# A change to a kernel

A Trainium2 kernel in Tile. Each change is traced through the code before it is run; then its result is given, and at the end why.

## The inputs

From the reference program:

~~~python
D_MODEL = 1024
BATCH = 1
SEQ = 1024
DEPTH = 2
HEAD_DIM = 64
N_MIXERS = 2
A_Q_HEADS = 16
A_KV_HEADS = 4
A_HALF_WINDOW = 128
B_GROUPS = ((128, 1), (512, 4), (2048, 16))
B_Q_HEADS = 8
B_KV_HEADS = 2
D_FF = -(-8 * D_MODEL // (3 * 256)) * 256
A_QKV = (A_Q_HEADS + 2 * A_KV_HEADS) * HEAD_DIM
B_QKV = len(B_GROUPS) * (B_Q_HEADS + 2 * B_KV_HEADS) * HEAD_DIM
A_OUT = A_Q_HEADS * HEAD_DIM
B_OUT = B_Q_HEADS * HEAD_DIM
N_A_LAYERS = (DEPTH + 1) // 2
N_B_LAYERS = DEPTH // 2
RMS_EPS = 1e-6
NEG = -1e30
kernel_name = "hybrid_window_dilated_alibi_encoder"
_drawn_inputs = setup_inputs
def setup_inputs(seed: int = 0) -> dict:
    key = jax.random.key(seed)
    ks = jax.random.split(key, 16)
    D = D_MODEL
    nrm = lambda k, shape, scale: jax.random.normal(k, shape, jnp.float32) * scale
    return {
        "x": nrm(ks[0], (BATCH, SEQ, D), 1.0),
        "c": nrm(ks[1], (BATCH, D), 1.0),
        "ada_w": nrm(ks[2], (DEPTH, D, 6 * D), 0.5 * D ** -0.5),
        "ada_b": nrm(ks[3], (DEPTH, 6 * D), 0.1),
        "norm_mix": 1.0 + nrm(ks[4], (DEPTH, D), 0.05),
        "norm_ffn": 1.0 + nrm(ks[5], (DEPTH, D), 0.05),
        "ffn_w_in": nrm(ks[6], (DEPTH, D, 2 * D_FF), D ** -0.5),
        "ffn_w_out": nrm(ks[7], (DEPTH, D_FF, D), D_FF ** -0.5),
        "a_w_in": nrm(ks[8], (N_A_LAYERS, D, A_QKV), D ** -0.5),
        "a_w_out": nrm(ks[9], (N_A_LAYERS, A_OUT, D), A_OUT ** -0.5),
        "a_sink": nrm(ks[10], (N_A_LAYERS, A_Q_HEADS), 0.5),
        "b_w_in": nrm(ks[11], (N_B_LAYERS, D, B_QKV), D ** -0.5),
        "b_w_out": nrm(ks[12], (N_B_LAYERS, B_OUT, D), B_OUT ** -0.5),
        "final_norm": 1.0 + nrm(ks[13], (D,), 0.05),
    }
def setup_inputs(seed=0):
    import zlib
    import numpy as np
    out = dict(_drawn_inputs(seed))
    spreads = {}
    factors = {'norm_mix': 5.23, 'a_sink': 64.0}
    for name, (base, spread) in spreads.items():
        noise = np.random.default_rng([zlib.crc32(name.encode()), seed]).standard_normal(out[name].shape)
        drawn = base * np.exp(spread * noise) if base else spread * noise
        out[name] = jnp.asarray(drawn.astype(out[name].dtype))
    for name, factor in factors.items():
        out[name] = (out[name] * factor).astype(out[name].dtype)
    return out
~~~

## The kernel

This version passes the check below. Parts that the changes do not touch are left out, as marked.

~~~python
from collections import deque
from contextlib import ExitStack
import concourse.bass as bass
import concourse.tile as tile
from concourse import mybir
F = mybir.dt.float32
R = mybir.dt.float32r
I32 = mybir.dt.int32
AF = mybir.ActivationFunctionType
ALU = mybir.AluOpType
AX = mybir.AxisListType
P = 128
D = 1024
KT = D // P
T = 1024
HT = 512
NF = 22
# ... lines 18 to 20 left out
SLOPE_A = [2.0 ** (-8.0 * k / 16) for k in range(1, 17)]
SLOPE_B = [2.0 ** (-8.0 * k / 24) for k in range(1, 25)]
# ... lines 23 to 25 left out
V_NM, V_NF, V_FN, V_C, V_AB = 0, 16, 32, 40, 48
V_W = 144
N_FIRST = 6
FIRST_D = ((0, 1), (1, 1), (2, 2), (4, 2), (6, 2))
def f32(ap):
    return ap.bitcast(F)
def halves(t):
    return slice(t * HT, (t + 1) * HT)
def head_rows(par):
    return slice(64 * par, 64 * par + 64), slice(64 - 64 * par, 128 - 64 * par)
class Trunk:
    def __init__(self, ctx, tc, a, out, layers=(0, 1)):
        self.tc, self.nc, self.a, self.out, self.layers = tc, tc.nc, a, out, layers
        self.ctx = ctx
        self.w_low = self.nc.gpsimd
        self.t2 = 3
        self.plan, self.ready = deque(), deque()
    def sb(self, name):
        return self.tc.tile_pool(name=name, bufs=1, reuse_waits="tile")
    def psum(self, name):
        return self.tc.tile_pool(name=name, bufs=1, space=bass.MemoryType.PSUM, reuse_waits="tile")
    def setup(self):
        nc, ctx, a = self.nc, self.ctx, self.a
# ... lines 49 to 54 stand in the diff
        self.vec = c.tile([P, V_W], F, name="vec")
        self.ones = c.tile([P, P], F, name="ones")
        self.cond = c.tile([P, KT], F, name="cond")
        self.mod = c.tile([P, 2, 48], F, name="mod")
        self.gain = c.tile([P, 2, 2, KT], F, name="gain")
        self.sink = c.tile([P, 2, 16], F, name="sink")
# ... lines 61 to 63 left out
        nc.scalar.activation(self.cond, self.vec[:, V_C:V_C + KT], AF.Silu)
# ... lines 65 to 69 left out
    def ada_columns(self, layer, acc, tr, pool, cols):
# ... lines 71 to 75 left out
        ps = self.psn.tile([P, HT], F, name="ps_n", tag="n")
# ... lines 77 to 79 left out
        bias = self.vec[:, V_AB + 48 * layer:V_AB + 48 * layer + 48]
# ... lines 81 to 85 left out
    def ada_steps(self, layer, chunks, pool, bufs=2):
        nc = self.nc
        for c in chunks:
            acc = pool.tile([P, D], F, name="ada_acc", tag="ada_acc", bufs=1)
            for k in range(KT):
                w = pool.tile([P, D], F, name="ada_w", tag="ada_w", bufs=bufs)
                nc.sync.dma_start(w, self.a["ada_w"][layer, k * P:(k + 1) * P, c * D:(c + 1) * D])
                s = self.cond[:, k:k + 1]
                if k == 0:
                    nc.vector.tensor_scalar(acc, w, s, None, op0=ALU.mult)
                else:
                    nc.vector.scalar_tensor_tensor(acc, w, s, acc, op0=ALU.mult, op1=ALU.add)
                yield
            tr = pool.tile([P, D], F, name="ada_t", tag="ada_w", bufs=bufs)
            self.ada_columns(layer, acc, tr, pool, slice(8 * c, 8 * c + 8))
            if c in (1, 4):
                self.ada_gain(layer, c // 3, 0, KT)
            yield
    def split_w(self, w, raw):
        self.nc.scalar.activation(w[:, 0], raw, AF.Copy)
        self.w_low.tensor_tensor(w[:, 1], raw, f32(w[:, 0]), op=ALU.subtract)
    def load_w(self, src, w):
        pool, n = self.raw[0]
        self.raw.rotate(1)
        raw = pool.tile([P, D], F, name="raw", tag="raw", bufs=n)
# ... lines 111 to 113 left out
    def fetch(self):
        key = self.plan.popleft()
        src = self.a[key[0]][key[1:]]
        self.ready.append((key, self.load_w(src, self.main.tile([P, 2, D], R, name="w", tag="w", bufs=2))))
# ... lines 118 to 123 left out
    def new_ssq(self, pool):
        return pool.tile([P, HT], F, name="ssq", tag="ssq", bufs=1)
    def square(self, x, k, ssq, pool):
        nc = self.nc
        if k == 0:
            nc.scalar.activation(ssq, x, AF.Square)
        else:
            sq = pool.tile([P, HT], F, name="sq", tag="t2", bufs=self.t2)
            nc.scalar.activation(sq, x, AF.Square)
            nc.vector.tensor_tensor(ssq, ssq, sq, op=ALU.add)
    def rms(self, ssq, pool):
        nc = self.nc
        ps = self.psn.tile([P, HT], F, name="ps_n", tag="n")
        for j in range(4):
            nc.tensor.matmul(ps[:, j:j + 1], lhsT=ssq[:, j * P:(j + 1) * P], rhs=self.ones[:, 0:1], start=True, stop=True)
        st = self.main.tile([P, 3, 4], F, name="st", tag="nst", bufs=2)
        v, y, t = st[:, 0], st[:, 1], st[:, 2]
        nc.scalar.activation(v, ps[:, 0:4], AF.Copy, bias=EPS, scale=1.0 / D)
        nc.gpsimd.tensor_scalar(y.bitcast(I32), v.bitcast(I32), -0.5, float(0x5F3759DF), op0=ALU.mult, op1=ALU.add)
        for _ in range(3):
            nc.gpsimd.tensor_tensor(t, y, y, op=ALU.mult)
            nc.gpsimd.tensor_tensor(t, t, v, op=ALU.mult)
            nc.gpsimd.tensor_scalar(t, t, -0.5, 1.5, op0=ALU.mult, op1=ALU.add)
            nc.gpsimd.tensor_tensor(y, y, t, op=ALU.mult)
        dg = pool.tile([P, HT], F, name="dg", tag="t2", bufs=self.t2)
        for j in range(4):
            nc.vector.tensor_scalar(dg[:, j * P:(j + 1) * P], self.ident, y[:, j:j + 1], None, op0=ALU.mult)
        rb = self.psn.tile([P, HT], F, name="ps_n", tag="n")
        nc.tensor.matmul(rb, lhsT=self.ones, rhs=dg, start=True, stop=True)
        return rb
    def htile(self, shape, dtype=R):
        return self.main.tile([P] + shape, dtype, name="h", tag="h", bufs=8)
    def modulate(self, x, k, rb, layer, j, pool, h):
        nc = self.nc
        sh = self.mod[:, layer, 24 * j + k:24 * j + k + 1]
        t = pool.tile([P, HT], F, name="ht", tag="t2", bufs=self.t2)
        nc.vector.scalar_tensor_tensor(t, x, self.gain[:, layer, j, k:k + 1], rb, op0=ALU.mult, op1=ALU.mult)
        nc.scalar.activation(h[0], t, AF.Identity, bias=sh)
        nc.vector.scalar_tensor_tensor(h[1], t, sh, f32(h[0]), op0=ALU.add, op1=ALU.subtract)
    def new_h(self):
        out = []
        for _ in range(KT // 2):
# ... lines 166 to 176 stand in the diff
        mm(ps, lhsT=w[0], rhs=x[0], start=first, stop=False)
        mm(ps, lhsT=w[0], rhs=x[1], start=False, stop=False)
        mm(ps, lhsT=w[1], rhs=x[0], start=False, stop=last)
    def project(self, ps, w, h, n=KT):
        wv = w.rearrange("p s (k f) -> p s k f", f=P)
# ... lines 182 to 209 stand in the diff
        act = self.act_tiles(f)[0]
        s = self.pool.tile([P, HT], F, name="silu", tag="t2", bufs=self.t2)
        nc.scalar.activation(s, gate, AF.Silu)
        u = self.pool.tile([P, HT], F, name="u", tag="t2", bufs=self.t2)
        nc.vector.tensor_tensor(u, s, up, op=ALU.mult)
        nc.scalar.activation(act[:, 0, halves(t)], u, AF.Copy)
        nc.vector.tensor_tensor(act[:, 1, halves(t)], u, f32(act[:, 0, halves(t)]), op=ALU.subtract)
    def up(self, f, ts=(0, 1)):
        pss = {}
        for gu in range(2):
            w = self.weight("ffn_w_in", self.layer, f, gu)
            for t in ts:
                pss[gu, t] = ps = self.bank()
                self.project(ps, w, self.hf[t])
                self.step()
        for t in ts:
            self.swiglu(f, t, pss[0, t], pss[1, t])
        if 1 in ts:
            self.load_w(self.a["ffn_w_out"][self.layer, f * P:(f + 1) * P, :], self.act_tiles(f)[1])
    def down(self, fs, finish=None):
        for t in range(2):
            ssq = self.new_ssq(self.pool) if finish else None
            for d in range(KT):
                dd = slice(d * P, (d + 1) * P)
                ps = self.bank()
                for f in fs:
                    act, wo = self.acts[f]
                    self.acc3(ps, (wo[:, 0, dd], wo[:, 1, dd]), (act[:, 0, halves(t)], act[:, 1, halves(t)]), f == fs[0], f == fs[-1])
                self.residual(self.xs[t][d], ps, self.layer, 5, d)
                if finish:
# ... lines 240 to 247 stand in the diff
        prev = None
        for blk in blocks:
            for i, f in enumerate(blk):
                self.up(f, (1,) if f < early else (0, 1))
# ... lines 252 to 255 left out
    def probs(self, psp, att, qs, kh, kl, rows, lo, hi, bias, sink, n, l, width, bufs):
        nc = self.nc
        pt = [att.tile([P, width], F, name="p", tag="p", bufs=bufs) for _ in range(4)]
        for g in range(4):
            ps = psp.tile([P, HT], F, name="ps_s", tag="s", bufs=2)
            nc.tensor.matmul(ps[:, lo:hi], lhsT=qs[g], rhs=kh, start=True, stop=False)
            nc.tensor.matmul(ps[:, lo:hi], lhsT=qs[g][rows], rhs=kl, start=False, stop=True)
# ... lines 263 to 277 stand in the diff
                nc.vector.tensor_scalar(pt[g][:, lo:hi], pt[g][:, lo:hi], r[:, g:g + 1], None, op0=ALU.mult)
            else:
                nc.scalar.activation(pt[g][:, lo:hi], pt[g][:, lo:hi], AF.Copy, scale=r[:, g:g + 1])
        return pt
    def weigh(self, psp, att, pt, chunks, out, low, par):
        nc = self.nc
        own, other = head_rows(par)
        po = psp.tile([P, HT], F, name="ps_o", tag="o", bufs=1)
        for i, (col, v) in enumerate(chunks):
            tp = psp.tile([P, HT], F, name="ps_t", tag="t", bufs=2)
            for g in range(4):
                nc.tensor.transpose(tp[:, g * P:(g + 1) * P], pt[g][:, col:col + P], self.ident)
            pp = att.tile([P, 2, HT], R, name="pp", tag="pp", bufs=3)
# ... lines 291 to 296 left out
        nc.vector.tensor_tensor(out, pv[other], low, op=ALU.add)
    def stack_q(self, ps, par, out, view=lambda ap: ap):
# ... lines 299 to 301 left out
        nc.vector.scalar_tensor_tensor(out[other], view(ps[own]), 0.125, f32(out[own]), op0=ALU.mult, op1=ALU.subtract)
    def bias_tiles(self, pool, dist, slopes, bufs):
        bs = []
        for s in slopes:
            b = pool.tile([P, 384], F, name="bias", tag="bias", bufs=bufs)
# ... lines 307 to 324 stand in the diff
        att = self.att = self.kqv.enter_context(self.sb("att_a"))
        self.kh = [att.tile([P, T], R, name=f"kh{i}") for i in range(4)]
        self.kl = [att.tile([P, T], R, name=f"kl{i}") for i in range(2)]
        self.vt = att.tile([P, 8, 4, P], R, name="vt")
        self.q = {}
# ... lines 330 to 337 stand in the diff
            xs = [[], []]
            def load_x(t, i):
                xs[t].append(self.htile([4, HT], F) if (t, i) == (1, 0) else st.tile([P, 4, HT], F, name="xs", tag="xs", bufs=2))
                nc.sync.dma_start(xs[t][i], a["x"][4 * i:4 * i + 4, :, halves(t)].rearrange("k p q -> p k q"))
            def tiles(t):
                return [xs[t][k // 4][:, k % 4] for k in range(KT)]
            for i in range(2):
                load_x(0, i)
            self.setup_late()
            ssq = self.new_ssq(st)
# ... lines 348 to 354 stand in the diff
            def load_ada(d0, n):
                ws = []
                for i in range(n):
                    w = self.htile([2 * D], F)
                    nc.sync.dma_start(w, a[f"ada_w0_{d0}"][:, 2 * i * D:2 * (i + 1) * D])
                    ws += [w[:, c:c + 2 * P * n] for c in range(0, 2 * D, 2 * P * n)]
                wss.append(ws)
            for c in FIRST_D[:2]:
                load_ada(*c)
            for ci, (d0, n) in enumerate(FIRST_D):
                ws = wss[ci]
# ... lines 366 to 382 left out
                for j in range(2):
                    c = slice(8 * j + d0, 8 * j + d0 + n)
                    nc.vector.tensor_tensor(self.mod[:, 0, c], pa[:, j * n:j * n + n], self.vec[:, V_AB:V_AB + 48][:, c], op=ALU.add)
                self.ada_gain(0, 0, d0, d0 + n)
                for d in range(d0, d0 + n):
                    raw = st.tile([P, N_FIRST * P], F, name="raw1", tag="raw1", bufs=3)
                    nc.sync.dma_start(raw, a["a_w_first"][d])
                    self.modulate(tiles(0)[d], d, rb, 0, 0, st, h[0][d])
                    wf = self.main.tile([P, 2, D], R, name="w", tag="w", bufs=2)[:, :, 0:N_FIRST * P]
                    self.split_w(wf, raw)
                    for i in range(N_FIRST):
                        c = slice(i * P, (i + 1) * P)
# ... lines 395 to 401 stand in the diff
            for i in range(2, N_FIRST):
                self.q_out_a((i - 2) // 4, (i - 2) % 4, 0, pss[i])
        return h
    def k_out_a(self, j, t, ps):
        nc = self.nc
        for par in range(2):
            own, other = head_rows(par)
            hd = self.kh[2 * j + par]
            nc.scalar.activation(hd[own, halves(t)], ps[own], AF.Copy)
            nc.scalar.activation(hd[other, halves(t)], ps[own], AF.Copy)
            nc.vector.tensor_tensor(self.kl[j][own, halves(t)], ps[own], f32(hd[own, halves(t)]), op=ALU.subtract)
    def q_out_a(self, p, g, t, ps):
        for par in range(2):
            o = self.att.tile([P, HT], R, name="q", tag="q", bufs=16)
            self.stack_q(ps, par, o)
            self.q[(p, g, par, t)] = o
    def layer_a(self, h, x_src):
        nc, a, sb = self.nc, self.a, self.sb
        self.t2 = 4
# ... lines 421 to 442 stand in the diff
            bg = self.ada_steps(0, (2, 3, 4), pre, 4)
            def step(n):
                for _ in range(n):
                    next(bg, None)
            for g in range(4):
                if 2 + 4 + g >= N_FIRST:
                    q_tile(1, g, 0)
                    step(2)
            w = pre.tile([P, 2, KT, 256], R, name="wv")
# ... lines 452 to 468 stand in the diff
            p, par, t = hd // 2, hd % 2, b // 4
            lo, hi = (0 if b > 0 else P), (384 if b < 7 else 256)
            k0 = (b - 1) * P
            own, _ = head_rows(par)
            c = slice((b % 4) * P, (b % 4) * P + P)
            ml = wk.tile([P, 2, 4], F, name="ml", tag="ml", bufs=6)
            return self.probs(psp, wk, [q[(p, g, par, t)][:, c] for g in range(4)], kh[hd][:, k0 + lo:k0 + hi], kl[p][own, k0 + lo:k0 + hi],
                              own, lo, hi, bias, [self.sink[:, s, 4 * hd:4 * hd + 4] for s in range(2)], ml[:, 0], ml[:, 1], 384, 11)
        def second(hd, b, pt, oT):
# ... lines 478 to 480 left out
            os = wk.tile([P, HT], F, name="os", tag="t2", bufs=self.t2)
            osv = os.rearrange("p (g q) -> p g q", q=P)
            self.weigh(psp, wk, pt, [(c * P, vt[:, b - 1 + c, hd]) for c in cs], osv[own], osv[other], par)
            osv = osv[own]
            c = slice((b % 4) * P, (b % 4) * P + P)
            nc.scalar.activation(oT[p][0][own, :, c], osv, AF.Copy)
# ... lines 487 to 496 stand in the diff
        units = [(t, hd, b) for t in range(2) for hd in range(4) for b in range(4 * t, 4 * t + 4)]
        pend = deque()
        done = 0
        for i, (t, hd, b) in enumerate(units):
            if i % 16 == 0:
                oTs.append([[self.htile([4, HT]) for _ in range(2)] for _ in range(2)])
            if b % 4 == 0:
                bias = self.bias_tiles(wk, dist, SLOPE_A[4 * hd:4 * hd + 4], 6)
            pend.append((hd, b, first(hd, b, bias), oTs[t]))
# ... lines 506 to 513 left out
        while fill:
            fill.popleft()()
# ... lines 516 to 524 stand in the diff
            out_proj(ps, d, oTs[1])
            x = self.xs[1][d]
# ... lines 527 to 535 stand in the diff
        dram = self.dram
        vd = dram.tile([T, 3, 2, P], F, name="vd")
        qd = dram.tile([3, 4, 2, P, T], F, name="qd")
        od = [None, dram.tile([P, 4, T], F, name="od1"), dram.tile([P, 4, T], F, name="od2")]
        sd = [[dram.tile([2, 64, 64], F, name=f"sd{t}_{i}") for i in range(3)] for t in range(2)]
        ad = [[dram.tile([8, HT], F, name=f"ad{t}_{i}") for i in range(3)] for t in range(2)]
# ... lines 542 to 559 stand in the diff
            off, n = DIST[gi]
            dist[gi] = kp.tile([P, n], F, name=f"dist{gi}")
# ... lines 562 to 567 left out
        def part(gi, t, ap):
            if gi == 0:
                return ap[:, halves(t)]
# ... lines 571 to 583 stand in the diff
                src = view(gi)(ps[own])
                nc.scalar.activation(part(gi, t, kh[par][own]), src, AF.Copy)
# ... lines 586 to 592 stand in the diff
            nc.scalar.activation(vs[:, :, 0:64], pv, AF.Copy)
# ... lines 594 to 625 stand in the diff
            v = wk.tile([P, 8, P], R, name="v", tag="v", bufs=3)
            src = vd[:, gi, kv]
            if gi == 0:
                nc.sync.dma_start(f32(v[:, 1:8]), src[64:T - 64].rearrange("(c p) d -> p c d", p=P))
                nc.sync.dma_start(f32(v[64:128, 0]), src[0:64])
                nc.sync.dma_start(f32(v[0:64, 0]), src[T - 64:T])
            elif gi == 1:
                for r in range(4):
                    nc.sync.dma_start(f32(v[:, 2 * r:2 * r + 2]), src.rearrange("(c p r) d -> r p c d", p=P, r=4)[r])
# ... lines 635 to 638 left out
        def first(gi, kv, u, q2, bias, v):
            own, _ = head_rows(kv)
            kh, kl = ks[gi]
            lo, hi, k0, bo = 0, 256, 0, 0
# ... lines 643 to 646 left out
            elif gi == 1:
                k0 = (u // 2) * 256
                bo = 0 if u % 2 else P
# ... lines 650 to 653 left out
            ml = wk.tile([P, 2, 4], F, name="ml", tag="ml", bufs=6)
            su = u if gi != 1 else u % 2 * 4 + u // 2
# ... lines 656 to 662 stand in the diff
                if lo:
                    nc.gpsimd.memset(pt[g][:, 0:lo], 0.0)
                if gi == 0 and hi < 256:
                    nc.gpsimd.memset(pt[g][:, hi:256], 0.0)
            return pt, chunks
        def second(gi, kv, u, pt, chunks):
            own, other = head_rows(kv)
            os = wk.tile([P, 4, P], F, name="os", tag="os", bufs=3)
# ... lines 671 to 675 left out
        def stat_out(gi, t):
            n = 64 if gi == 2 else 32
            so = wk.tile([64, 2, P], F, name="so", tag="so", bufs=1)
            for s in range(2):
                tp = psp.tile([P, HT], F, name="ps_t", tag="t", bufs=2)
                src = stats[gi][:, s].rearrange("p k g u -> p (k g) u")
                tq = tp[0:n, 0:P]
                dst = sd[t][gi][s]
# ... lines 684 to 699 left out
        def combine(t):
# ... lines 701 to 704 left out
            ml = wk.tile([64, 2, 3, 64], F, name="ml_all", tag="ml_all", bufs=1)
            for gi in range(3):
                nc.sync.dma_start(ml[:, :, gi], sd[t][gi].rearrange("s p j -> p s j"))
            wt = wk.tile([64, 3, 64], F, name="wt", tag="wt", bufs=1)
            top = wk.tile([64, 2, 64], F, name="top", tag="top", bufs=1)
            for s in range(2):
                nc.vector.tensor_copy(wt[:, 1].rearrange("p (i r) -> p i r", r=4), ml[:, s, 1].rearrange("p (r i) -> p i r", r=4))
                nc.vector.tensor_copy(wt[:, 2].rearrange("p (i u r) -> p i u r", u=8, r=2), ml[:, s, 2].rearrange("p (u r i) -> p i u r", u=8, r=2))
                nc.vector.tensor_copy(ml[:, s, 1:3], wt[:, 1:3])
            m, l = ml[:, 0], ml[:, 1]
            nc.vector.tensor_tensor(top[:, 0], m[:, 0], m[:, 1], op=ALU.min)
            nc.vector.tensor_tensor(top[:, 0], top[:, 0], m[:, 2], op=ALU.min)
# ... lines 717 to 743 stand in the diff
                nc.vector.tensor_tensor(oT[1][:, g], s, f32(oT[0][:, g]), op=ALU.subtract)
            return [(oT[0][:, g], oT[1][:, g]) for g in range(4)]
        wcur = {}
        def out_proj(ps, d, oT):
# ... lines 748 to 757 stand in the diff
        for gi in (1, 0):
            fill.extend([lambda gi=gi, t=t: k_tile(gi, t) for t in range(2)])
            if gi:
                fill.extend([lambda gi=gi, g=g, t=t: q_tile(gi, g, t) for g in range(4) for t in range(2)])
            else:
                fill.extend([lambda gi=gi, g=g, t=t: q_tile(gi, g, t) for t in range(2) for g in range(4)])
        fill.extend([lambda d=d: out_0(d) for d in range(KT)])
        units = [(2, kv, u) for kv in range(2) for u in range(8)]
        units += [(1, kv, u) for kv in range(2) for u in range(8)]
# ... lines 767 to 777 left out
        for i, (gi, kv, u) in enumerate(units):
# ... lines 779 to 787 left out
            if u % (8 if gi else 4) == 0:
                bias = self.bias_tiles(wk, dist[gi], SLOPE_B[8 * gi + 4 * kv:8 * gi + 4 * kv + 4], 5)
# ... lines 790 to 796 stand in the diff
                done += 1
            if len(pend) > 2:
# ... lines 799 to 801 left out
        stat_out(0, 1)
        oTs[1] = combine(1)
# ... lines 804 to 811 stand in the diff
            out_proj(ps, d, oTs[1])
            x = self.xs[1][d]
# ... lines 814 to 822 stand in the diff
        if self.layers[0] == 0:
            h = self.start()
        else:
            h = self.start_plain()
        x_src = a["x"]
        for n, layer in enumerate(self.layers):
            self.w_low = nc.gpsimd
            early = (self.layer_a if layer == 0 else self.layer_b)(h, x_src)
            self.w_low = nc.vector
            last = n == len(self.layers) - 1
            h = []
            x_src = None if last else self.dram.tile([KT, P, T], F, name="xd")
            def finish(t, ssq):
                if last:
                    rb = self.rms(ssq, self.pool)
                    for k in range(KT):
                        y = self.pool.tile([P, HT], F, name="y", tag="t2", bufs=self.t2)
# ... lines 840 to 853 stand in the diff
            for _ in self.ada_steps(1, range(6), st):
                pass
            for t in range(2):
                ssq = self.new_ssq(st)
                xs = [st.tile([P, HT], F, name=f"xs{t}_{k}") for k in range(KT)]
                for k in range(KT):
                    nc.sync.dma_start(xs[k], a["x"][k, :, halves(t)])
                    self.square(xs[k], k, ssq, st)
                h.append(self.norm_half(xs, ssq, 1, 0, st))
# ... lines 863 to 927 left out
~~~

## The check

Each version is built for the chip and then run in the instruction-level simulator with its race detector on. The run must end, and the outputs must be finite and agree with the reference within bounds. A version can fail by a data race, a semaphore race, a deadlock, NaN or inf, wrong values, a read of memory that it has not written, or a refusal by the build. The simulator fills memory that was never written with NaN and refuses most reads of bytes that still belong to an earlier tile. Tile gives a tile its slot at its first write; tiles of one tag take their slots in the order in which the code first writes them, while other ready work may be reordered; a deadlock over slots is found when the kernel is built.

## Change 1, to the kernel above

~~~diff
--- before.py
+++ after.py
@@ -49,6 +49,7 @@
         self.const = ctx.enter_context(self.sb("const"))
         self.main = ctx.enter_context(self.sb("main"))
         self.psn = ctx.enter_context(self.psum("psn"))
+        self.banks = deque([(self.psn, 2)])
         self.dram = ctx.enter_context(self.tc.tile_pool(name="dram", bufs=1, space=bass.MemoryType.DRAM))
         c = self.const
         self.cst = c.tile([P, C_W], F, name="cst")
@@ -166,11 +167,12 @@
             h = self.htile([2, 2, HT])
             out += [(h[:, 0, 0], h[:, 0, 1]), (h[:, 1, 0], h[:, 1, 1])]
         return out
-    def norm_half(self, xs, ssq, layer, j, pool):
+    def norm_half(self, xs, ssq, layer, j, pool, later=0):
         rb = self.rms(ssq, pool)
         h = self.new_h()
-        for k in range(KT):
-            self.modulate(xs[k], k, rb, layer, j, pool, h[k])
+        with self.tc.high_priority(offset=-later):
+            for k in range(KT):
+                self.modulate(xs[k], k, rb, layer, j, pool, h[k])
         return h
     def acc3(self, ps, w, x, first, last):
         mm = self.nc.tensor.matmul
@@ -182,28 +184,32 @@
         for k in range(n):
             self.acc3(ps, (wv[:, 0, k], wv[:, 1, k]), h[k], k == 0, k == n - 1)
     def project_rows(self, ps, w, h, c):
+        ws = [(v[:, 0, k], v[:, 1, k]) for v in w for k in range(v.shape[2])]
         for k in range(KT):
-            self.acc3(ps, (h[k][0][:, c], h[k][1][:, c]), (w[:, 0, k], w[:, 1, k]), k == 0, k == KT - 1)
+            self.acc3(ps, (h[k][0][:, c], h[k][1][:, c]), ws[k], k == 0, k == KT - 1)
     def residual(self, x, ps, layer, c, d):
         self.nc.vector.scalar_tensor_tensor(x, ps, self.mod[:, layer, c * 8 + d:c * 8 + d + 1], x, op0=ALU.mult, op1=ALU.add)
     def ffn_begin(self, layer, name):
         self.layer = layer
         self.fes = ExitStack()
-        self.pool = self.fes.enter_context(self.sb("ffn_" + name))
+        px0, self.pact, self.paux, self.pool, px1 = (self.fes.enter_context(self.sb(n + name)) for n in ("x0_", "act_", "aux_", "ffn_", "x1_"))
         self.psf = self.fes.enter_context(self.psum("psf_" + name))
-        self.raw = deque([(self.pool, 2)])
-        self.xs = [[self.pool.tile([P, HT], F, name=f"x{t}_{k}") for k in range(KT)] for t in range(2)]
+        self.raw = deque([(self.main, 1), (self.paux, 1)])
+        self.banks = deque([(self.psn, 2)] * 2 + [(self.psf, 5)] * 5)
+        self.xs = [[pool.tile([P, HT], F, name=f"x{t}_{k}") for k in range(KT)] for t, pool in enumerate((px0, px1))]
         self.hf = [None, None]
         self.acts = {}
         self.bg = None
     def bank(self):
-        return self.psf.tile([P, HT], F, name="ps_d", tag="d", bufs=7)
+        pool, n = self.banks[0]
+        self.banks.rotate(-1)
+        return pool.tile([P, HT], F, name="ps_d", tag="d", bufs=n)
     def step(self):
         if self.bg is not None:
             next(self.bg, None)
     def act_tiles(self, f):
         if f not in self.acts:
-            self.acts[f] = (self.pool.tile([P, 2, T], R, name="act", tag="act", bufs=3), self.pool.tile([P, 2, D], R, name="wo", tag="wo", bufs=3))
+            self.acts[f] = (self.pact.tile([P, 2, T], R, name="act", tag="act", bufs=3), self.pact.tile([P, 2, D], R, name="wo", tag="wo", bufs=3))
         return self.acts[f]
     def swiglu(self, f, t, gate, up):
         nc = self.nc
@@ -240,8 +246,8 @@
                     self.square(self.xs[t][d], d, ssq, self.pool)
             if finish:
                 finish(t, ssq)
-    def plan_ffn(self, layer, early):
-        self.plan.extend(("ffn_w_in", layer, f, gu) for f in [*range(early), *range(NF)] for gu in range(2))
+    def plan_up(self, layer, *fs):
+        self.plan.extend(("ffn_w_in", layer, f, gu) for f in fs for gu in range(2))
     def ffn(self, early, finish):
         todo = []
         blocks = [[0]] + [[f, f + 1] for f in range(1, NF - 3, 2)] + [[NF - 3, NF - 2, NF - 1]]
@@ -263,15 +269,16 @@
             nc.vector.tensor_tensor_reduce(pt[g][:, lo:hi], ps[:, lo:hi], bias[g][:, lo:hi], -1.0,
                                            -NEG if sink is None else sink[1][:, g:g + 1],
                                            op0=ALU.add, op1=ALU.min, accum_out=n[:, g:g + 1])
-        st = att.tile([P, 2, 4], F, name="st", tag="st", bufs=6)
-        e, r = st[:, 0], st[:, 1]
         if sink is not None:
+            st = att.tile([P, 2, 4], F, name="st", tag="st", bufs=6)
+            e, r = st[:, 0], st[:, 1]
             nc.vector.tensor_tensor(e, sink[0], n, op=ALU.add)
             nc.scalar.activation(e, e, AF.Exp)
         for g in range(4):
             nc.scalar.activation(pt[g][:, lo:hi], pt[g][:, lo:hi], AF.Exp, bias=n[:, g:g + 1], scale=-1.0, accum_out=l[:, g:g + 1])
-        if sink is not None:
-            nc.vector.tensor_tensor(l, l, e, op=ALU.add)
+        if sink is None:
+            return pt
+        nc.vector.tensor_tensor(l, l, e, op=ALU.add)
         nc.vector.reciprocal(r, l)
         for g in range(4):
             if g < 3:
@@ -307,18 +314,21 @@
             self.nc.gpsimd.tensor_scalar(b[:, 0:dist.shape[1]], dist, -s, None, op0=ALU.mult)
             bs.append(b)
         return bs
-    def out_spill(self, t, d, ps, layer, x_src, x_dst, pool):
+    def out_spill(self, t, d, ps, layer, x_src, x_dst, ssq, pool):
         nc = self.nc
         x = pool.tile([P, HT], F, name="xst", tag="t2", bufs=self.t2)
         nc.sync.dma_start(x, x_src[d, :, halves(t)])
         self.residual(x, ps, layer, 2, d)
         nc.sync.dma_start(x_dst[d], x)
-    def reload(self, x_src, layer):
-        ssq = self.new_ssq(self.pool)
+        self.square(x, d, ssq, pool)
+    def spilled_h(self, x_src, ssq, layer, pool):
+        rb = self.rms(ssq, pool)
+        h = self.new_h()
         for k in range(KT):
-            self.nc.sync.dma_start(self.xs[0][k], x_src[k])
-            self.square(self.xs[0][k], k, ssq, self.pool)
-        self.hf[0] = self.norm_half(self.xs[0], ssq, layer, 1, self.pool)
+            x = pool.tile([P, HT], F, name="xst", tag="t2", bufs=self.t2)
+            self.nc.sync.dma_start(x, x_src[k])
+            self.modulate(x, k, rb, layer, 1, pool, h[k])
+        return h
     def start(self):
         nc, a = self.nc, self.a
         self.kqv = ExitStack()
@@ -330,8 +340,13 @@
         self.plan.extend(("a_w_q", 1, g) for g in range(4) if 6 + g >= N_FIRST)
         self.plan.extend(("a_w_k", j) for j in range(2))
         self.plan.extend(("a_w_q", p, g) for p in range(2) for g in range(4))
-        self.plan.extend(("a_w_out", d) for _ in range(2) for d in range(KT))
-        self.plan_ffn(0, 1)
+        self.plan.extend(("a_w_out", d) for d in range(KT))
+        self.plan_up(0, 0)
+        self.plan.extend(("a_w_out", d) for d in range(KT))
+        self.plan_up(0, 1)
+        self.plan_up(0, *range(NF))
+        if 1 in self.layers:
+            self.plan_b()
         self.raw2_es = ExitStack()
         self.raw2 = self.raw2_es.enter_context(self.sb("raw2"))
         with self.sb("start") as st, self.psum("ps_start") as psp:
@@ -348,7 +363,7 @@
             for k in range(KT):
                 self.square(tiles(0)[k], k, ssq, st)
             rb = self.rms(ssq, st)
-            pss = [psp.tile([P, HT], F, name=f"ps{i}") for i in range(N_FIRST)]
+            pss = [self.bank() for _ in range(2)] + [psp.tile([P, HT], F, name=f"ps{i}") for i in range(N_FIRST - 2)]
             h = [self.new_h()]
             ssq1 = st.tile([P, HT], F, name="ssq1")
             wss = []
@@ -395,7 +410,7 @@
                         self.acc3(pss[i], (wf[:, 0, c], wf[:, 1, c]), h[0][d], d == 0, d == KT - 1)
             for j in range(2):
                 self.k_out_a(j, 0, pss[j])
-            self.raw = deque([(self.att, 1), (self.raw2, 1)])
+            self.raw = deque([(self.main, 1), (self.raw2, 1)])
             for _ in range(2):
                 self.fetch()
             h.append(self.norm_half(tiles(1), ssq1, 0, 0, st))
@@ -421,22 +436,21 @@
         layer = 0
         es = ExitStack()
         psp = es.enter_context(self.psum("psa"))
+        self.banks = deque([(self.psn, 2)])
         kh, kl, vt, q = self.kh, self.kl, self.vt, self.q
         x_mid = self.dram.tile([KT, P, HT], F, name="x_mid_a")
-        def bank():
-            return psp.tile([P, HT], F, name="ps_d", tag="d", bufs=2)
         def k_tile(j, t):
-            ps = bank()
+            ps = self.bank()
             self.project(ps, self.weight("a_w_k", j), h[t])
             self.k_out_a(j, t, ps)
         def v_tile(w, tb):
-            ps = bank()[:, 0:256]
+            ps = self.bank()[:, 0:256]
             self.project_rows(ps, w, h[tb // 4], slice((tb % 4) * P, (tb % 4) * P + P))
             pv = ps.rearrange("p (h d) -> p h d", d=64)
             nc.scalar.activation(vt[:, tb, :, 0:64], pv, AF.Copy)
             nc.vector.tensor_tensor(vt[:, tb, :, 64:128], pv, f32(vt[:, tb, :, 0:64]), op=ALU.subtract)
         def q_tile(p, g, t):
-            ps = bank()
+            ps = self.bank()
             self.project(ps, self.weight("a_w_q", p, g), h[t])
             self.q_out_a(p, g, t, ps)
         with self.raw2_es, sb("pre") as pre:
@@ -452,17 +466,17 @@
             for i in range(2):
                 self.load_w(a["a_w_v"][i], w[:, :, 4 * i:4 * i + 4].rearrange("p s k f -> p s (k f)"))
             for tb in range(4):
-                v_tile(w, tb)
+                v_tile([w], tb)
                 step(2)
             for j in range(2):
                 k_tile(j, 1)
                 step(2)
             for tb in range(4, 8):
-                v_tile(w, tb)
+                v_tile([w], tb)
                 step(2)
             step(99)
         wk = es.enter_context(sb("work_a"))
-        self.raw = deque([(self.att, 1)])
+        self.raw = deque([(self.main, 1)])
         dist = wk.tile([P, 384], F, name="dist")
         nc.sync.dma_start(dist, a["dist"][:, 0:384])
         def first(hd, b, bias):
@@ -487,10 +501,15 @@
             nc.gpsimd.tensor_tensor(oT[p][1][own, :, c], osv, f32(oT[p][0][own, :, c]), op=ALU.subtract)
         def out_proj(ps, d, oT):
             self.project(ps, self.weight("a_w_out", d), [(oT[k // 4][0][:, k % 4], oT[k // 4][1][:, k % 4]) for k in range(KT)])
+        spill = {}
         def out_0(d):
-            ps = bank()
+            ps = self.bank()
             out_proj(ps, d, oTs[0])
-            self.out_spill(0, d, ps, layer, x_src, x_mid, wk)
+            if d == 0:
+                spill["ssq"] = self.new_ssq(wk)
+            self.out_spill(0, d, ps, layer, x_src, x_mid, spill["ssq"], wk)
+            if d == KT - 1:
+                spill["h"] = self.spilled_h(x_mid, spill["ssq"], layer, wk)
         oTs = []
         fill = deque([lambda p=p, g=g: q_tile(p, g, 1) for p in range(2) for g in range(4)])
         fill.extend([lambda d=d: out_0(d) for d in range(KT)])
@@ -516,9 +535,10 @@
         es.close()
         self.kqv.close()
         self.ffn_begin(layer, "a")
-        self.reload(x_mid, layer)
-        for _ in self.ada_steps(0, (5,), self.pool):
-            pass
+        self.hf[0] = spill["h"]
+        self.up(0, (0,))
+        for k in range(KT):
+            nc.sync.dma_start(self.xs[0][k], x_mid[k])
         ssq = self.new_ssq(self.pool)
         for d in range(KT):
             ps = self.bank()
@@ -527,9 +547,21 @@
             nc.sync.dma_start(x, x_src[d, :, halves(1)])
             self.residual(x, ps, layer, 2, d)
             self.square(x, d, ssq, self.pool)
-        self.up(0, (0,))
+        self.up(1, (0,))
         self.hf[1] = self.norm_half(self.xs[1], ssq, layer, 1, self.pool)
-        return 1
+        for _ in self.ada_steps(0, (5,), self.paux):
+            pass
+        return 2
+    def plan_b(self):
+        for t in range(2):
+            self.plan.append(("b_w_k", 2))
+            self.plan.extend(("b_w_q", 2, g) for g in range(4))
+        self.plan.extend([("b_w_k", 1)] * 2 + [("b_w_q", 1, g) for g in range(4) for t in range(2)])
+        self.plan.extend([("b_w_k", 0)] * 2 + [("b_w_q", 0, g) for t in range(2) for g in range(4)])
+        self.plan.extend(("b_w_out", d) for d in range(4))
+        self.plan_up(1, 0, 1)
+        self.plan.extend(("b_w_out", d) for d in range(4))
+        self.plan_up(1, 2, *range(NF))
     def layer_b(self, h, x_src):
         nc, a, sb = self.nc, self.a, self.sb
         layer = 1
@@ -542,18 +574,9 @@
         x_mid = dram.tile([KT, P, HT], F, name="x_mid_b")
         es = ExitStack()
         psp = es.enter_context(self.psum("psb"))
+        self.banks = deque([(self.psn, 2)])
         kp = es.enter_context(sb("att_b"))
-        for t in range(2):
-            self.plan.append(("b_w_k", 2))
-            self.plan.extend(("b_w_q", 2, g) for g in range(4))
-        self.plan.extend([("b_w_k", 1)] * 2 + [("b_w_q", 1, g) for g in range(4) for t in range(2)])
-        self.plan.extend([("b_w_k", 0)] * 2 + [("b_w_q", 0, g) for t in range(2) for g in range(4)])
-        self.plan.extend(("b_w_out", d) for d in range(4))
-        self.plan.extend(("ffn_w_in", 1, 0, gu) for gu in range(2))
-        self.plan.extend(("b_w_out", d) for d in range(4))
-        self.plan.extend(("ffn_w_in", 1, 1, gu) for gu in range(2))
-        self.plan_ffn(1, 0)
-        self.raw = deque([(kp, 2)])
+        self.raw = deque([(self.main, 1), (kp, 1)])
         stats = [kp.tile([P, 2, 2, 4, 8], F, name=f"stat{i}") for i in range(3)]
         dist = {}
         for gi in range(3):
@@ -571,13 +594,11 @@
             n = (0, 4, 16)[gi]
             w = HT // n
             return ap.rearrange("p (r i) -> p r i", r=n)[:, :, t * w:(t + 1) * w]
-        def bank():
-            return psp.tile([P, HT], F, name="ps_d", tag="d", bufs=2)
         def k_tile(gi, t):
             if gi not in ks:
                 ks[gi] = ([kp.tile([P, T], R, name="kh", tag="kh", bufs=4) for _ in range(2)], kp.tile([P, T], R, name="kl", tag="kl", bufs=2))
             kh, kl = ks[gi]
-            ps = bank()
+            ps = self.bank()
             self.project(ps, self.weight("b_w_k", gi), h[t])
             for par in range(2):
                 own, other = head_rows(par)
@@ -586,7 +607,7 @@
                 nc.scalar.activation(part(gi, t, kh[par][other]), src, AF.Copy)
                 nc.vector.tensor_tensor(part(gi, t, kl[own]), src, f32(part(gi, t, kh[par][own])), op=ALU.subtract)
         def v_tile(w, tb, pool):
-            ps = bank()[:, 0:384]
+            ps = self.bank()[:, 0:384]
             self.project_rows(ps, w, h[tb // 4], slice((tb % 4) * P, (tb % 4) * P + P))
             pv = ps.rearrange("p (h d) -> p h d", d=64)
             vs = pool.tile([P, 6, P], R, name="vs", tag="vs", bufs=2)
@@ -594,32 +615,34 @@
             nc.vector.tensor_tensor(vs[:, :, 64:128], pv, f32(vs[:, :, 0:64]), op=ALU.subtract)
             nc.sync.dma_start(vd[tb * P:(tb + 1) * P].rearrange("p g h d -> p (g h) d"), f32(vs))
         def q_tile(gi, g, t):
-            ps = bank()
+            ps = self.bank()
             self.project(ps, self.weight("b_w_q", gi, g), h[t])
             for par in range(2):
                 o = kp.tile([P, HT], R, name="qo", tag="qo", bufs=3)
                 dst = qd[gi, g, par]
                 n = (1, 4, 16)[gi]
                 self.stack_q(ps, par, o if gi == 0 else o.rearrange("p (r i) -> p r i", r=n), view(gi))
-                if gi == 0:
-                    nc.sync.dma_start(dst[:, halves(t)], f32(o))
-                elif gi == 1:
+                if gi == 1:
                     nc.sync.dma_start(part(1, t, dst), f32(o).rearrange("p (r i) -> p r i", r=4))
                 else:
-                    nc.sync.dma_start(dst.rearrange("p (j u s) -> p u j s", u=2, s=64)[:, t], f32(o).rearrange("p (j s) -> p j s", s=64))
+                    nc.sync.dma_start(dst[:, halves(t)], f32(o))
+        self.w_low = nc.vector
         with sb("pre_b") as pre:
-            w = pre.tile([P, 2, KT, 384], R, name="wv")
+            raws = [pre.tile([P, 768], F, name="rawv", tag="rawv", bufs=2) for _ in range(4)]
+            w = []
             for t in range(2):
                 k_tile(2, t)
+                for g in range(4):
+                    q_tile(2, g, t)
+                    if t == 0:
+                        w.append(pre.tile([P, 2, 768], R, name=f"wv{g}"))
+                        nc.sync.dma_start(raws[g], a["b_w_v"][g])
+                        self.split_w(w[g], raws[g])
                 if t == 0:
-                    for i in range(4):
-                        raw = pre.tile([P, 768], F, name="rawv", tag="rawv", bufs=2)
-                        nc.sync.dma_start(raw, a["b_w_v"][i])
-                        self.split_w(w[:, :, 2 * i:2 * i + 2].rearrange("p s k f -> p s (k f)"), raw)
+                    w = [x.rearrange("p s (k f) -> p s k f", f=384) for x in w]
                 for tb in range(4 * t, 4 * t + 4):
                     v_tile(w, tb, pre)
-                for g in range(4):
-                    q_tile(2, g, t)
+        self.w_low = nc.gpsimd
         self.t2 = 3
         wk = es.enter_context(sb("work_b"))
         def v_load(gi, kv):
@@ -656,7 +679,7 @@
             m, l = stats[gi][:, 0, kv, :, su], stats[gi][:, 1, kv, :, su]
             qs = [q2[:, g, (u % 2) * P:(u % 2) * P + P] for g in range(4)]
             pt = self.probs(psp, wk, qs, kh[kv][:, k0 + lo:k0 + hi], kl[own, k0 + lo:k0 + hi], own, lo, hi,
-                            [b[:, bo:] for b in bias], None, ml[:, 0], ml[:, 1], 256, 11)
+                            [b[:, bo:] for b in bias], None, ml[:, 0], ml[:, 1], 256, 9)
             nc.gpsimd.tensor_copy(m, ml[:, 0])
             nc.gpsimd.tensor_copy(l, ml[:, 1])
             for g in range(4):
@@ -717,27 +740,35 @@
             for gi in range(3):
                 nc.vector.tensor_tensor(wt[:, gi], top[:, 0], m[:, gi], op=ALU.subtract)
             nc.scalar.activation(wt, wt, AF.Exp)
-            nc.vector.tensor_tensor(wt, wt, l, op=ALU.mult)
-            nc.vector.tensor_tensor(top[:, 1], wt[:, 0], wt[:, 1], op=ALU.add)
-            nc.vector.tensor_tensor(top[:, 1], top[:, 1], wt[:, 2], op=ALU.add)
+            nc.vector.tensor_tensor(l, wt, l, op=ALU.mult)
+            nc.vector.tensor_tensor(top[:, 1], l[:, 0], l[:, 1], op=ALU.add)
+            nc.vector.tensor_tensor(top[:, 1], top[:, 1], l[:, 2], op=ALU.add)
             nc.vector.reciprocal(top[:, 1], top[:, 1])
             al = []
             for gi in range(3):
                 nc.vector.tensor_tensor(wt[:, gi], wt[:, gi], top[:, 1], op=ALU.mult)
                 nc.sync.dma_start(ad[t][gi].rearrange("h (c j) -> (h c) j", j=64), wt[:, gi])
-                al.append(self.htile([4, HT], F))
-                for kv in range(2):
-                    nc.sync.dma_start(al[gi][64 * kv:64 * kv + 64], ad[t][gi][4 * kv:4 * kv + 4].unsqueeze(0).broadcast_to([64, 4, HT]))
+                if t == 0:
+                    full = self.htile([4, HT], F)
+                    al.append([full[:, g] for g in range(4)])
+                    for kv in range(2):
+                        nc.sync.dma_start(full[64 * kv:64 * kv + 64], ad[t][gi][4 * kv:4 * kv + 4].unsqueeze(0).broadcast_to([64, 4, HT]))
+                else:
+                    two = [wk.tile([P, 2, HT], F, name="al", tag=tag, bufs=3) for tag in ("v", "pp")]
+                    al.append([two[g // 2][:, g % 2] for g in range(4)])
+                    for i in range(2):
+                        for kv in range(2):
+                            nc.sync.dma_start(two[i][64 * kv:64 * kv + 64], ad[t][gi][4 * kv + 2 * i:4 * kv + 2 * i + 2].unsqueeze(0).broadcast_to([64, 2, HT]))
             oT = [self.htile([4, HT]) for _ in range(2)]
             for g in range(4):
                 s = wk.tile([P, HT], F, name="s", tag="t2", bufs=self.t2)
                 w2 = wk.tile([P, HT], F, name="w2", tag="t2", bufs=self.t2)
                 w3 = wk.tile([P, HT], F, name="w3", tag="t2", bufs=self.t2)
                 nc.vector.tensor_tensor(w3.rearrange("p (i j r) -> p j r i", j=8, r=2), o3[:, g].rearrange("p (j r i) -> p j r i", r=2, i=32),
-                                        al[2][:, g].rearrange("p (i j r) -> p j r i", j=8, r=2), op=ALU.mult)
+                                        al[2][g].rearrange("p (i j r) -> p j r i", j=8, r=2), op=ALU.mult)
                 nc.vector.tensor_tensor(w2.rearrange("p (i r) -> p r i", r=4), o2[:, g].rearrange("p (r i) -> p r i", r=4),
-                                        al[1][:, g].rearrange("p (i r) -> p r i", r=4), op=ALU.mult)
-                nc.vector.tensor_tensor(s, o1[t][:, g], al[0][:, g], op=ALU.mult)
+                                        al[1][g].rearrange("p (i r) -> p r i", r=4), op=ALU.mult)
+                nc.vector.tensor_tensor(s, o1[t][:, g], al[0][g], op=ALU.mult)
                 nc.gpsimd.tensor_tensor(w2, w2, w3, op=ALU.add)
                 nc.vector.tensor_tensor(s, s, w2, op=ALU.add)
                 nc.scalar.activation(oT[0][:, g], s, AF.Copy)
@@ -748,10 +779,15 @@
             if d % 2 == 0:
                 wcur[0] = self.weight("b_w_out", d // 2)
             self.project(ps, wcur[0].rearrange("p s (e f) -> p s e f", e=2)[:, :, d % 2], oT, 4)
+        spill = {}
         def out_0(d):
-            ps = bank()
+            ps = self.bank()
             out_proj(ps, d, oTs[0])
-            self.out_spill(0, d, ps, layer, x_src, x_mid, wk)
+            if d == 0:
+                spill["ssq"] = self.new_ssq(wk)
+            self.out_spill(0, d, ps, layer, x_src, x_mid, spill["ssq"], wk)
+            if d == KT - 1:
+                spill["h"] = self.spilled_h(x_mid, spill["ssq"], layer, wk)
         o1 = [wk.tile([P, 4, HT], F, name=f"o1_{t}") for t in range(2)]
         oTs = [None, None]
         fill = deque()
@@ -790,7 +826,14 @@
                 v = v_load(gi, kv)
             if u % 2 == 0:
                 q2 = wk.tile([P, 4, 256], R, name="q2", tag="q2", bufs=2)
-                nc.sync.dma_start(f32(q2), qd[gi, :, kv, :, u * P:(u + 2) * P].rearrange("g p c -> p g c"))
+                src = qd[gi, :, kv].rearrange("g p c -> p g c")
+                if gi == 2:
+                    for i in range(2):
+                        for t in range(2):
+                            c, d = 64 * (2 * i + t), t * HT + 64 * (u + i)
+                            nc.sync.dma_start(f32(q2[:, :, c:c + 64]), src[:, :, d:d + 64])
+                else:
+                    nc.sync.dma_start(f32(q2), src[:, :, u * P:(u + 2) * P])
             pend.append((gi, kv, u) + first(gi, kv, u, q2, bias, v))
             while done < want(i) - 1e-9:
                 fill.popleft()()
@@ -804,8 +847,11 @@
         es.close()
         self.t2 = 4
         self.ffn_begin(layer, "b")
-        self.reload(x_mid, layer)
+        self.hf[0] = spill["h"]
         self.up(0, (0,))
+        for k in range(KT):
+            nc.sync.dma_start(self.xs[0][k], x_mid[k])
+        self.up(1, (0,))
         ssq = self.new_ssq(self.pool)
         for d in range(KT):
             ps = self.bank()
@@ -814,9 +860,9 @@
             nc.sync.dma_start(x, x_src[d, :, halves(1)])
             self.residual(x, ps, layer, 2, d)
             self.square(x, d, ssq, self.pool)
-        self.up(1, (0,))
+        self.up(2, (0,))
         self.hf[1] = self.norm_half(self.xs[1], ssq, layer, 1, self.pool)
-        return 2
+        return 3
     def run(self):
         nc, a = self.nc, self.a
         self.setup()
@@ -840,14 +886,15 @@
                         nc.vector.scalar_tensor_tensor(y, self.xs[t][k], self.vec[:, V_FN + k:V_FN + k + 1], rb, op0=ALU.mult, op1=ALU.mult)
                         nc.sync.dma_start(self.out[k, :, halves(t)], y)
                 else:
-                    h.append(self.norm_half(self.xs[t], ssq, self.layers[n + 1], 0, self.pool))
+                    h.append(self.norm_half(self.xs[t], ssq, self.layers[n + 1], 0, self.pool, 200 * t))
                     for k in range(KT):
                         nc.sync.dma_start(x_src[k, :, halves(t)], self.xs[t][k])
-            self.bg = None if last else self.ada_steps(self.layers[n + 1], (1, 0, 2, 3, 4, 5), self.pool)
+            self.bg = None if last else self.ada_steps(self.layers[n + 1], (1, 0, 2, 3, 4, 5), self.paux)
             self.ffn(early, finish)
             self.fes.close()
     def start_plain(self):
         nc, a = self.nc, self.a
+        self.plan_b()
         self.setup_late()
         h = []
         with self.sb("startp") as st:
~~~

### Trace

1. Hunks in order.
- setup: `self.banks`, psn tag "d" with 2 banks.
- `norm_half`: a priority offset around the modulates.
- `project_rows`: takes a list of weight tiles.
- `ffn_begin`/`bank`/`act_tiles`: five SBUF pools, raw in main and paux, banks 2 in psn and 5 in psf.
- `plan_up`, `plan_b`: order of the weight queue.
- `probs`: returns unnormalised `pt` without a sink.
- `out_spill`/`spilled_h`: ssq and h for half 0 are made in the attention phase.
- start: two of six accumulators in psn.
- layer_a: shared bank, spill h, early 2.
- layer_b: v weights as four tiles, `qd` layout for gi 2, `p` bufs 9, `combine` weights and `al` placement, early 3.
- run: later=200*t, ada in paux.

2. PSUM banks. psn holds tag "n" (1, the pool default) and "d" (2), so 3. Layer A's psa has s 2, o 1, t 2, so 5, total 8. The old total was 1 + 2 + 5 = 8. FFN: 3 + 5 = 8, old 1 + 7 = 8. Start: 3 + 4 = 7 beside whatever `pa` uses; the old figure was 1 + 6 = 7 beside the same tile. No growth anywhere. `self.banks.rotate(-1)` walks psn, psn, psf five times, with the matching `bufs` in each pair, and each tile is first written by its own matmul group in code order. Every group in a `bank()` tile has its own bank, so one such group's start flag cannot clear another's written bits (the Trainium skill's PSUM page makes that region a whole bank).

3. Weight queue, layer A. Plan: a_w_out x8, f0 (2 keys), a_w_out x8, f1, then f0..f21. Code: eight `out_0`, `self.up(0, (0,))`, eight `out_proj`, `self.up(1, (0,))`, then ffn with early = 2, where `(1,) if f < early` gives halves 1 of f0 and f1, and both halves from f2. Equal. Layer B: per t, k then four q; the code now runs k_tile, four q_tile, then v_tile (v uses no plan key). Then, after the k and q keys of gi 1 and gi 0, out 4 (each serving two d), f0, f1, out 4, f2, f0..f21. Code: up(0), up(1), out_proj, up(2), `return 3`. Equal. `plan_b` now runs in both starts and is gone from layer_b, so it is queued once.

4. FFN slots. With early = 3, acts 0, 1, 2 occupy all three "act" slots before ffn begins. Does f3 find one? Blocks are [0], [1,2], [3,4]; f3 takes act 0's slot, free once down([0]) has read it. The place of `down` inside `ffn` is left out; with the down right after the first up a block of two following a block of two has three tiles at once, and the last block [19,20,21] after [17,18] needs the down to come no later than that. That placement puts down([0]) after up(1), before f3. The wo tiles are first written at `if 1 in ts`, in order 0, 1, 2. Closed, as far as printed lines go.

5. "h" slots (8) in layer A. oTs[0] takes 4, oTs[1] takes 4, `spill["h"]` 4. The spill h is written after `out_0(7)`, whose matmuls are the last readers of oTs[0]. Live: 4 + 4 = 8. Then `hf[1]` takes 4 after the out_proj loop has consumed oTs[1]. Fits. Layer B: combine(0) takes three `al`, two oT and the tiles behind `o2`/`o3` (lines left out; two tiles if each is [4, HT]), 7 in all. Spill h takes 4 once these are read. combine(1) takes 2 + 2 with spill h still live: 8. With the old three `al` it would be 11, which is why `al` moves to wk tags. Closed.

6. `al` in tags "v" and "pp". The v tile is [P,8,P] = 4096 bytes, pp is [P,2,HT] = 4096, the new tile [P,2,HT] = 4096; bufs=3 in all cases and three of each are made. Earlier holders are attention operands whose readers do not depend on combine(1). Contents: g = 3, kv = 1: `two[1][64:128, 1]` is loaded from `ad` row 4+2+1 = 7 = 4*kv+g. Both partition halves and both columns of each tile are written. Closed.

7. Normalisation. `pt` now carries exp(m-s) without 1/l. Combine: wt = exp(top-m), `l` = wt*l, top[1] = sum of l, wt/top[1]. Output is sum(wt*o)/sum(wt*l), the same quotient. `l` is `ml[:, 1]`, its own region, and is not read later. `st`, `e`, `r` are touched only with a sink; the sink path keeps its order. Finite: l is at least about 1 at the group's own maximum. Closed.

8. `qd` for gi 2. `o` has columns j*64+s. Write: column t*512 + 64j + s. Read: c = 64*(2i+t), d = t*512 + 64*(u+i). For u = 6, i = 1, t = 1: q2 columns 192..255 from 960..1023, j = 7, half 1. The old layout j*128 + t*64 + s gave 960..1023 read into 192..255. The same data arrive, and all 256 columns are covered. gi 0 falls to the else branch unchanged.

9. The inner `for i in range(2)` overwrites the unit index `i`. What reads it after? `while done < want(i)`: at even u of gi 2 it sees want(1). At odd u (unit 15 included) `i` is the true value, so the fill catches up before unit 16, where gi 1 begins and needs its k and q tiles. Only pacing moves. Whether lines 799-801 read `i` is not shown.

10. v weights. `raws` makes four tiles over two slots; the slot comes at the first write, and raws[2] waits for split 0, whose readers wait for nothing later. `w.append` then the rearrange to [P,2,2,384] gives 4*2 = 8 entries in `ws`. Layer A passes `[w]` with shape[2] = 8. Before the first v_tile all four are written. Closed.

11. Order of values. `spilled_h` needs mod chunks 3, 4 of layer 0: `ada_steps(0, (2, 3, 4))` is drained by `step(99)`. Layer 1: 54 steps against 2*2 + 20*4 = 84 `step` calls. Chunk 5 of layer 0 now follows hf[1] but precedes ffn's `residual(..., 5, d)`. x_mid is written per d before `spilled_h` and the xs[0] loads read it; DRAM tiles are tracked. The "n" bank: rb is released when the modulates finish, which need only oTs[0]'s slots. No cycle.

12. Space. Layer A's work gains ssq, 2048 bytes. main: w 16384, h 65536, raw 4096, nst 128 = 86144. att: 16384+8192+16384+32768 = 73728 (raw moved out). work: p 16896, pp 12288, t2 8192, bias 9216, dist 1536, ml 192, st 192, ssq 2048 = 50560. Sum 210432. const without cst: 576+512+32+384+128+128 = 1760, giving 212192 of about 212,800. This leaves about 600 bytes for `cst`; `C_W` is left out, and a 128-column identity would be 512, total 212704. It fits on that guess, barely. Layer B: ssq +2048, p -2048, st -192: no growth. FFN stays well below.

13. Priority: `high_priority(offset=-later)` gives 0 or -200. At t = 1 it only delays modulates of the last half; no later tile of that pool's t2 tag waits behind them in a cycle. Whether a negative offset is accepted cannot be seen.

14. Weighing. Queues, slots, banks, layouts and algebra close. The riskiest new access is the h slot use of `spill["h"]`, closed by `out_0(7)` being the last reader of oTs[0] and by `al` in wk. What remains is layer A's space, within a few hundred bytes with one width unseen. The forecast is a pass, with a refusal for space as the main alternative.

Verdict before the run: it passes the check (chance of passing: 77 in 100).

### Result

The version passed the check.

## Why change 1 passed

A near version deadlocked:

~~~text
DeadlockException: Deadlock detected!
Tile raw_13788 (needed by I-13789, InstDMACopy from kernel.py::112) is waiting for a slot of tag 'raw' (without tag= or offset=, a tile's tag is its name) of pool 'main' (bufs=1); all of that tag's slots are held by raw_13718.
Tile h_13559 (needed by I-13560, InstDMACopy from kernel.py::753) is waiting for a slot of tag 'h' (without tag= or offset=, a tile's tag is its name) of pool 'main' (bufs=8); all of that tag's slots are held by h_13384, h_13385, h_13386, h_13387, h_13521, h_13523, h_13549, h_13554.
If the tiles on a line above must be live at the same time, raise bufs= for their tag or give some of them another tag.
[cut]
~~~

From that version to this one:

~~~diff
--- before.py
+++ after.py
@@ -749,7 +749,15 @@
                 nc.vector.tensor_tensor(wt[:, gi], wt[:, gi], top[:, 1], op=ALU.mult)
                 nc.sync.dma_start(ad[t][gi].rearrange("h (c j) -> (h c) j", j=64), wt[:, gi])
-                al.append(self.htile([4, HT], F))
-                for kv in range(2):
-                    nc.sync.dma_start(al[gi][64 * kv:64 * kv + 64], ad[t][gi][4 * kv:4 * kv + 4].unsqueeze(0).broadcast_to([64, 4, HT]))
+                if t == 0:
+                    full = self.htile([4, HT], F)
+                    al.append([full[:, g] for g in range(4)])
+                    for kv in range(2):
+                        nc.sync.dma_start(full[64 * kv:64 * kv + 64], ad[t][gi][4 * kv:4 * kv + 4].unsqueeze(0).broadcast_to([64, 4, HT]))
+                else:
+                    two = [wk.tile([P, 2, HT], F, name="al", tag=tag, bufs=3) for tag in ("v", "pp")]
+                    al.append([two[g // 2][:, g % 2] for g in range(4)])
+                    for i in range(2):
+                        for kv in range(2):
+                            nc.sync.dma_start(two[i][64 * kv:64 * kv + 64], ad[t][gi][4 * kv + 2 * i:4 * kv + 2 * i + 2].unsqueeze(0).broadcast_to([64, 2, HT]))
             oT = [self.htile([4, HT]) for _ in range(2)]
             for g in range(4):
@@ -758,8 +766,8 @@
                 w3 = wk.tile([P, HT], F, name="w3", tag="t2", bufs=self.t2)
                 nc.vector.tensor_tensor(w3.rearrange("p (i j r) -> p j r i", j=8, r=2), o3[:, g].rearrange("p (j r i) -> p j r i", r=2, i=32),
-                                        al[2][:, g].rearrange("p (i j r) -> p j r i", j=8, r=2), op=ALU.mult)
+                                        al[2][g].rearrange("p (i j r) -> p j r i", j=8, r=2), op=ALU.mult)
                 nc.vector.tensor_tensor(w2.rearrange("p (i r) -> p r i", r=4), o2[:, g].rearrange("p (r i) -> p r i", r=4),
-                                        al[1][:, g].rearrange("p (i r) -> p r i", r=4), op=ALU.mult)
-                nc.vector.tensor_tensor(s, o1[t][:, g], al[0][:, g], op=ALU.mult)
+                                        al[1][g].rearrange("p (i r) -> p r i", r=4), op=ALU.mult)
+                nc.vector.tensor_tensor(s, o1[t][:, g], al[0][g], op=ALU.mult)
                 nc.gpsimd.tensor_tensor(w2, w2, w3, op=ALU.add)
                 nc.vector.tensor_tensor(s, s, w2, op=ALU.add)
~~~

The rule, from the message and the check's text: the writer of a new `h` tile waits until one of the 8 slots of main's tag `h` is free. In layer B the count reaches the limit at `combine(1)`. `spill["h"]` holds 4 slots, and its readers come only in the FFN, from `self.hf[0] = spill["h"]` and `self.up(0, (0,))` on. The `oT` pair takes 2. The passing line `two = [wk.tile([P, 2, HT], F, name="al", tag=tag, bufs=3) for tag in ("v", "pp")]` keeps the alphas out of `h`, so 4 + 2 + 2 = 8, where the third term is likely the pair behind `o2` and `o3`.

In the near version the alphas were `self.htile([4, HT], F)`. Its message names the holders: h_13384 to h_13387, four in a row, likely the spilled h; h_13521 and h_13523, likely the o2/o3 pair; h_13549 and h_13554, likely the first two alphas. The waiting h_13559, a DMA at kernel.py::753, is then the third alpha, a ninth tile, with `oT` still to come: 11 in all. The spilled h is read only by FFN work behind `combine(1)`, and raw_13788 waits for the one main `raw` slot, so weights stall as well. The `v` and `pp` slots hold attention operands whose readers do not need `combine(1)`.

On a chip. No chip run of this version is shown, and a pass in the simulator leaves that open.

The trace in hindsight. The forecast was right. Step 5 decided it: 2 + 2 with the spilled h live is 8, and the old alphas would make 11; step 6 closed the borrowed tags. One overstatement, step 11: the modulates "need only oTs[0]'s slots". That holds in layer A (4 slots). In layer B `combine(0)` holds 7 by step 5, so 1 free + 2 from oTs[0] is 3 of 4; an alpha or o2/o3 slot must be free too. Steps 4 (placement of `down`), 5 (tiles behind o2/o3), 9 (lines after the unit loop), 12 (`C_W`) and 13 (negative offset) rested on left-out lines or guesses. The pass settles the build doubts: space fits, the offset is accepted, no slot cycle. The near message lists two further holders, consistent with step 5's guess.

To carry over. When a change makes a tile early and keeps it live across a later phase that draws on the same tag, count that phase's peak of live tiles against `bufs`, with the early tiles and those still to be allocated included. If tiles move to another tag to relieve it, check that tag's size, count and that its earlier readers do not wait for the moved tiles.
